# A change to a kernel

A Trainium2 kernel in raw Bass. Each change is traced through the code before it is run; then its result is given, and at the end why.

## The inputs

From the reference program:

~~~python
D_MODEL = 1024
BATCH = 1
SEQ = 256
DEPTH = 2
GRID_W = 64
RMS_EPS = 1e-6
LB_FLOOR = 1e-12
MASK_VALUE = -1e30
A_DK = 128
A_DV = A_DK
A_WIDTH = D_MODEL // 2
A_HEADS = A_WIDTH // A_DK
HGRN_CHUNK = 32
B_DH = 64
B_WIDTH = D_MODEL - A_WIDTH
B_HEADS = B_WIDTH // B_DH
NA_KR = 8
NA_KC = 16
C_CONFIGS = ((128, 1), (512, 4), (2048, 16))
C_GROUPS = len(C_CONFIGS)
C_DH = 64
C_WIDTH = D_MODEL // 2
C_HPG = C_WIDTH // C_DH
ATTN_BLOCK = 128
POOL_WINDOWS = (2, 4, 8, 16)
POOL_CH = D_MODEL - C_WIDTH
POOL_GC = POOL_CH // len(POOL_WINDOWS)
D_FF = ((8 * D_MODEL // 3 + 255) // 256) * 256
FFN_CONV = 3
EVEN_IN = 5 * A_WIDTH + 3 * B_WIDTH
ODD_IN = 3 * C_GROUPS * C_WIDTH + POOL_CH
MIX_W = D_MODEL
N_EVEN = (DEPTH + 1) // 2
N_ODD = DEPTH // 2
kernel_name = 'hybrid_hgrn2_natten_dilated_pool_encoder'
F32 = jnp.float32
_drawn_inputs = setup_inputs
def setup_inputs(seed: int = 0) -> dict:
    key = jax.random.key(seed)
    ks = jax.random.split(key, 20)
    nrm = lambda k, shape, s=1.0: s * jax.random.normal(k, shape, F32)
    return {
        'x': nrm(ks[0], (BATCH, SEQ, D_MODEL)),
        'c': nrm(ks[1], (BATCH, D_MODEL)),
        'ada_w': nrm(ks[2], (DEPTH, D_MODEL, 6 * D_MODEL), 0.5 * D_MODEL ** -0.5),
        'ada_b': nrm(ks[3], (DEPTH, 6 * D_MODEL), 0.02),
        'norm_mix_g': 1.0 + nrm(ks[4], (DEPTH, D_MODEL), 0.1),
        'norm_ffn_g': 1.0 + nrm(ks[5], (DEPTH, D_MODEL), 0.1),
        'even_w_in': nrm(ks[6], (N_EVEN, D_MODEL, EVEN_IN), D_MODEL ** -0.5),
        'even_w_out': nrm(ks[7], (N_EVEN, MIX_W, D_MODEL), MIX_W ** -0.5),
        'hgrn_lb_logits': nrm(ks[8], (N_EVEN, A_WIDTH)),
        'hgrn_norm_g': 1.0 + nrm(ks[9], (N_EVEN, A_DV), 0.1),
        'na_rpb': nrm(ks[10], (N_EVEN, B_HEADS, 2 * NA_KR - 1, 2 * NA_KC - 1), 0.1),
        'odd_w_in': nrm(ks[11], (N_ODD, D_MODEL, ODD_IN), D_MODEL ** -0.5),
        'odd_w_out': nrm(ks[12], (N_ODD, MIX_W, D_MODEL), MIX_W ** -0.5),
        'pool_w': nrm(ks[13], (N_ODD, len(POOL_WINDOWS), POOL_GC, POOL_GC), POOL_GC ** -0.5),
        'pool_scale': 1.0 + nrm(ks[14], (N_ODD, POOL_CH), 0.1),
        'ffn_w_up': nrm(ks[15], (DEPTH, D_MODEL, 2 * D_FF), D_MODEL ** -0.5),
        'ffn_conv_w': nrm(ks[16], (DEPTH, FFN_CONV, D_FF), FFN_CONV ** -0.5),
        'ffn_conv_b': nrm(ks[17], (DEPTH, D_FF), 0.02),
        'ffn_w_down': nrm(ks[18], (DEPTH, D_FF, D_MODEL), D_FF ** -0.5),
        'final_norm_g': 1.0 + nrm(ks[19], (D_MODEL,), 0.1),
    }
def setup_inputs(seed=0):
    import zlib
    import numpy as np
    out = dict(_drawn_inputs(seed))
    spreads = {}
    factors = {'hgrn_norm_g': 3.635, 'na_rpb': 8.0, 'pool_scale': 3.041, 'ffn_conv_b': 8.0}
    for name, (base, spread) in spreads.items():
        noise = np.random.default_rng([zlib.crc32(name.encode()), seed]).standard_normal(out[name].shape)
        drawn = base * np.exp(spread * noise) if base else spread * noise
        out[name] = __import__('jax').numpy.asarray(drawn.astype(out[name].dtype))
    for name, factor in factors.items():
        out[name] = (out[name] * factor).astype(out[name].dtype)
    return out
~~~

## The kernel

This version passes the check below. Parts that the changes do not touch are left out, as marked.

~~~python
from contextlib import ExitStack
from functools import partial
import numpy as np
import concourse.bass as bass
from concourse import mybir
ALU = mybir.AluOpType
ACT = mybir.ActivationFunctionType
AX_X = mybir.AxisListType.X
F32 = mybir.dt.float32
F32R = mybir.dt.float32r
I32 = mybir.dt.int32
P = 128
D = 1024
T = 256
KT = D // P
TT = T // P
# ... lines 17 to 20 left out
FT = D_FF // P
GRID_W, NA_KR, NA_KC = 64, 8, 16
NA_HEADS, DH = 8, 64
# ... lines 24 to 27 left out
SCALE = DH ** -0.5
UNIT = 2048
RAW = 4
SPLIT = 2
EI, EO, UP0, DN0, OI, OO, UP1, DN1, UNITS = (0, 16, 20, 42, 53, 73, 77, 99, 110)
# ... lines 33 to 40 stand in the diff
BETWEEN = tuple(range(7, 12))
def na_steps(p):
    return tuple(s for s in (2 * (p - NA_AT), 2 * (p - NA_AT) + 1) if 0 <= s < NA_STEPS)
ODD = (0, 2, 4, 6, 8, 10, 12, 14, 16, 18, 19, 1, 3, 5, 7, 9, 11, 13, 15, 17)
FIRST_HEADS, POOL_UNITS, LAST_SCORES = 9, 11, 17
# ... lines 46 to 51 left out
SB = 64
SMALL = 1 + LEVELS.index(SB)
# ... lines 54 to 58 left out
C_PICK = C_EPS + 1
C_HMEAN = C_PICK + 63
C_NAT = C_HMEAN + P
C_LVL = C_NAT + GRID_W
C_FLIP = C_LVL + (SMALL - 1) * SB
C_DIST = C_FLIP + P
C_INV = C_DIST + TT * ROW
C_ALL = C_INV + 4 * T
V_C, V_ADAB = 0, 8
V_NMIX, V_NFFN, V_FIN, V_PSC, V_LB, V_HG, V_CB = 104, 120, 136, 144, 148, 152, 153
V_CW = 197
# ... lines 70 to 108 left out
def encoder(nc, x, c, ada_w, ada_b, norm_mix_g, norm_ffn_g, even_w_in, even_w_out, hgrn_lb_logits, hgrn_norm_g,
            na_rpb, odd_w_in, odd_w_out, pool_w, pool_scale, ffn_w_up, ffn_conv_w, ffn_conv_b, ffn_w_down,
            final_norm_g, consts_in, out):
    with ExitStack() as ctx:
# ... lines 113 to 122 left out
        def sem(name):
            return ctx.enter_context(nc.semaphore(name))
        w_raw = sb("w_raw", [P, RAW, UNIT])
        at_w = place[0]
        w_hi = sb("w_hi", [P, SPLIT, UNIT], F32R)
        w_lo = sb("w_lo", [P, SPLIT, UNIT], F32R)
# ... lines 129 to 131 left out
        work = sb("work", [P, KT, T])
        consts = sb("consts", [P, C_ALL])
# ... lines 134 to 148 left out
        h_hi = sb("h_hi", [P, KT, T], F32R)
        h_lo = sb("h_lo", [P, KT, T], F32R)
        arena = place[0]
        assert arena + 69 * 1024 <= nc.sbuf_usable_end, (arena, nc.sbuf_usable_end)
        K = 1024
# ... lines 154 to 165 left out
        nbias = at("nbias", [P, NA_HEADS, 6, GRID_W], F32, arena + 32 * K)
# ... lines 167 to 192 left out
        pool_lo = at("pool_lo", [P, KT // 2, T], F32R, arena + 52 * K)
        late_home = [ada_raw[:, 0, :], ada_raw[:, 1, :], late_raw[:, 0, :], late_raw[:, 1, :]]
        late_slot = [j % 4 if j < 12 else j % 2 for j in range(24)]
        fin = work[:, 0:KT // 2, :].rearrange("p k t -> p (k t)").rearrange("p (k f) -> p k f", f=P)
        y_tok = at("y_tok", [P, TT, D], F32, arena + 52 * K)
# ... lines 198 to 204 stand in the diff
        mean_w = consts[:, C_MEAN:C_MEAN + P]
        hmean_w = consts[:, C_HMEAN:C_HMEAN + P]
        qT = ze[:, 0:2, :].rearrange("p u n -> p (u n)")
        fT = [ze[:, 2:4, :].rearrange("p u n -> p (u n)"), ze[:, 4:6, :].rearrange("p u n -> p (u n)")]
# ... lines 209 to 213 left out
        s_ident, s_const, s_x, s_rows = sem("s_ident"), sem("s_const"), sem("s_x"), sem("s_rows")
        bias_turned, bias_kept = sem("bias_turned"), sem("bias_kept")
        s_bias, s_odd, s_out = sem("s_bias"), sem("s_odd"), sem("s_out")
# ... lines 217 to 219 left out
        first_landed = [sem(f"first_landed{part}") for part in (0, 1)]
        spread_ready, y_ready, x_scaled, x_squared = sem("spread_ready"), sem("y_ready"), sem("x_scaled"), sem("x_squared")
        scale_gathered, scale_ready = sem("scale_gathered"), sem("scale_ready")
        w_landed = [sem(f"w_landed{i}") for i in range(RAW)]
        s_hi, s_lo, w_used = sem("s_hi"), sem("s_lo"), sem("w_used")
# ... lines 225 to 229 left out
        ada_used, acc_zeroed, mod_summed, mod_ready = sem("ada_used"), sem("acc_zeroed"), sem("mod_summed"), sem("mod_ready")
# ... lines 231 to 236 left out
        sq_added, half_used, sq_summed, fin_ready = sem("sq_added"), sem("half_used"), sem("sq_summed"), sem("fin_ready")
        z_evicted, x_updated, dve_chain = sem("z_evicted"), sem("x_updated"), sem("dve_chain")
        conv_mid, conv_taps, silu_ready, hid_ready, hid_hi_ready, hid_lo_ready = (
            sem("conv_mid"), sem("conv_taps"), sem("silu_ready"), sem("hid_ready"), sem("hid_hi_ready"),
# ... lines 241 to 247 stand in the diff
        wrapped = sem("wrapped")
        lb_diff, lb_exp, lb_ready, gate_act, gla_done, diag_taken, att_copied, att_ready = (
            sem("lb_diff"), sem("lb_exp"), sem("lb_ready"), sem("gate_act"),
            sem("gla_done"), sem("diag_taken"),
# ... lines 252 to 257 left out
        y_turned, y_copied = sem("y_turned"), [[sem(f"y_copied{t}{half}") for half in (0, 1)] for t in range(TT)]
# ... lines 259 to 280 left out
        def _(sp):
            def first_tile(k, half, landed):
                both = lambda a: a.rearrange("p (s n) -> p s n", s=2)[:, :, half * D // 2:(half + 1) * D // 2]
                sp.dma_start(both(ada_first[k]), both(ada_w[0, k * P:(k + 1) * P, 0:2 * D])).then_inc(landed[k], 16)
            sp.dma_start(rows_a[0:8, :], c.rearrange("o (k p) -> (o k) p", p=P)).then_inc(s_c, 16)
            sp.dma_start(consts[:, :C_HMEAN], consts_in[:, :C_HMEAN]).then_inc(s_ident, 16)
            first_tile(0, 0, lower_landed)
            sp.dma_start(x_tok[:], x.rearrange("b (t p) d -> p (b t) d", p=P)).then_inc(s_x, 16)
# ... lines 289 to 299 stand in the diff
            load_halves(1)
            for k in (2, 3, 4):
                first_tile(k, 1, upper_landed)
            load_halves(2)
            for k in (5, 6, 7):
                first_tile(k, 1, upper_landed)
            load_halves(3)
            def load(i, n, src, halves_of="k"):
                if not (isinstance(i, int) and 4 * i + n < RAW):
                    sp.wait_ge(s_lo, i * 8 + 2 * (n - RAW + 1))
                slot = n % RAW
                if halves_of == "k":
                    k = src.shape[1]
                    dst = w_raw[:, slot, :].rearrange("p (k n) -> p k n", k=k)
                    for part in (slice(0, k // 2), slice(k // 2, k)):
                        sp.dma_start(dst[:, part, :], src[:, part, :]).then_inc(w_landed[slot], 16)
                else:
                    dst = w_raw[:, slot, :].rearrange("p (k h n) -> p k h n", k=KT, h=2)
                    for h in (0, 1):
                        sp.dma_start(dst[:, :, h, :], src[:, :, h, :]).then_inc(w_landed[slot], 16)
            def columns(w):
                return w.rearrange("(k p) n -> p k n", p=P)
            def project(w, first, count, skip=0):
                stream(sp, first + skip, count - skip, 4,
                       lambda i, n: load(i, n, columns(w)[:, :, bass.ds(i * 1024 + (n - first) * 256, 256)]))
            def up(l, first):
                w = ffn_w_up[l].rearrange("(k p) (h n) -> p k h n", p=P, h=2)
                stream(sp, first, N_UP, 4,
                       lambda i, n: load(i, n, w[:, :, :, bass.ds(i * 512 + (n - first) * P, P)], "h"))
            def down(l, first):
                w = ffn_w_down[l].rearrange("(u k p) n -> u p k n", p=P, k=2)
                stream(sp, first, N_DN, 4, lambda i, n: load(i, n, w[bass.ds(i * 4 + (n - first), 1)]
                                                             .rearrange("u p k n -> p (u k) n")))
            def rest_tile(tile):
                sp.wait_ge(ada_used, ADA1 + tile - 1)
                k, q, slot = tile % KT, tile // KT, tile % 2
                sp.dma_start(ada_raw[:, slot, :], ada_w[0, k * P:(k + 1) * P, 2048 + q * 1024:3072 + q * 1024]).then_inc(
                    rest_landed[slot], 16)
            rpb_rows = 2 * NA_KC - 1
            def bias_rows(rr):
                first = (NA_KR - 1 - 2 - rr) * rpb_rows + NA_KC - 1 - (GRID_W - 1)
# ... lines 341 to 353 stand in the diff
                load(0, EO + n, columns(even_w_out[0])[:, :, n * 256:(n + 1) * 256])
                if n < N_EO - 1:
                    rest_tile(ADA1_POOL + n)
            sp.dma_start(consts[:, C_DIST:], consts_in[:, C_DIST:]).then_inc(s_odd, 16)
            sp.dma_start(poolw[:], pool_w[0].rearrange("g c d -> c g d")).then_inc(s_odd, 16)
            up(0, UP0)
            down(0, DN0)
            def late_tile(j):
                k, q, slot = j // 3, j % 3, late_slot[j]
                sp.wait_ge(ada_used, ADA3 + max([0] + [i + 1 for i in range(j) if late_slot[i] == slot]))
                sp.dma_start(late_home[slot], ada_w[1, k * P:(k + 1) * P, 2048 + q * 1024:3072 + q * 1024]).then_inc(
# ... lines 365 to 382 left out
            for half in (0, 1):
                for t in range(TT):
                    cols = slice(half * 512, (half + 1) * 512)
                    sp.wait_ge(y_copied[t][half], 1)
                    sp.dma_start(out[0, t * P:(t + 1) * P, cols], y_tok[:, t, cols]).then_inc(s_out, 16)
            sp.wait_ge(s_out, 16 * 2 * TT)
        @block.gpsimd
        def _(pool):
            def tile_in(l, k, q, slot, i2, t2):
                pool.wait_ge(ada_used, i2 * 2 + 2 * t2 + slot - 1)
                src = ada_w[l].rearrange("(k p) n -> k p n", p=P)[bass.ds(k, 1), :, q:q + 1024]
                pool.dma_start(ada_raw[:, slot, :], src.rearrange("k p n -> p (k n)")).then_inc(ada_landed[slot], 16)
# ... lines 395 to 424 left out
            pool.wait_ge(s_lo, 2 * (EO + 2))
# ... lines 426 to 436 left out
            pool.wait_ge(z_evicted, N_EI + POOL_UNITS)
            pool.wait_ge(s_odd, 32)
            pool.wait_ge(ada_used, ADA3 + 12)
# ... lines 440 to 454 left out
            for j in range(24, 32):
                pool.wait_ge(ada_used, ADA3 + j - 1)
# ... lines 457 to 461 left out
        def _(act):
            def split_hi(i, n, parts=(0, 1)):
                if isinstance(i, int) and n >= UNITS:
                    return
                if not isinstance(i, int) or n >= SPLIT:
                    act.wait_ge(w_used, i * 4 + n - SPLIT + 1)
                if isinstance(i, int) and n > 0 or not isinstance(i, int):
                    act.wait_ge(w_landed[n % RAW], (i + n // RAW + (1 if n % RAW else 0)) * 32)
                for half in parts:
                    if isinstance(i, int) and n == 0:
                        act.wait_ge(first_landed[half], 16)
                    part = slice(half * UNIT // 2, (half + 1) * UNIT // 2)
                    nc.scalar.activation(w_hi[:, n % SPLIT, part], w_raw[:, n % RAW, part], ACT.Copy).then_inc(s_hi, 1)
# ... lines 475 to 478 left out
            def rms(idx):
                act.wait_ge(norm_sum, idx)
                nc.scalar.activation(rcol[:, idx, :], aux[:, 0, 0:TT], ACT.Sqrt, bias=consts[:, C_EPS:C_EPS + 1]).then_inc(
# ... lines 482 to 487 left out
            def preload(func):
                nc.scalar.activation(table_sink[:], consts[:, C_EPS:C_EPS + 1], func)
            act.wait_ge(c_turned, 1)
            nc.scalar.activation(cact[:], aux[:, 1, 0:KT], ACT.Silu).then_inc(cact_ready, 1)
            act.wait_ge(s_x, 16)
            for t in range(TT):
                nc.scalar.activation(work[:, 4 * t:4 * t + 4, :].rearrange("p k n -> p (k n)"), x_tok[:, t, :], ACT.Square,
                                     accum_out=rcol[:, 0, t:t + 1]).then_inc(x_squared, 1)
            act.wait_ge(x_squared, TT)
            act.wait_ge(s_ident, 16)
            nc.scalar.activation(rcol[:, 0, :], rcol[:, 0, :], ACT.Sqrt, scale=1.0 / D,
                                 bias=consts[:, C_EPS:C_EPS + 1]).then_inc(rms_ready, 1)
            for b in range(4):
                act.wait_ge(x_turned, b + 1)
                nc.scalar.activation(xT[:, 2 * b:2 * b + 2, :].rearrange("p k t -> p (k t)"), big[:, b, :],
                                     ACT.Copy).then_inc(x_ready, 1)
            act.wait_ge(rstd_ready, 1)
            for t in range(TT):
                nc.scalar.activation(spread[:, t, :], ident, ACT.Copy, scale=rcol[:, 0, t:t + 1]).then_inc(spread_ready, 1)
            act.wait_ge(rows_turned, 1)
# ... lines 508 to 515 stand in the diff
                    act.wait_ge(half_ready if k < 4 else mod_ready, 1)
                    act.wait_ge(x_scaled, k + 1)
                    nc.scalar.activation(h_hi[:, k, :], work[:, k, :], ACT.Identity, bias=mods[:, 0, k:k + 1]).then_inc(h_hi_ready, 1)
            split_hi(0, 0, (0,))
            act.wait_ge(lower_gain, 1)
            scale_x(0, 2)
            shift_x(0, 2)
            scale_x(2, 4)
# ... lines 524 to 533 stand in the diff
                r = s - 3
                if 0 <= r < PAIRS:
                    act.wait_ge(attended, 2 * r + 2)
                    nc.scalar.activation(work[:, 4 + r // 2, (r % 2) * P:(r % 2 + 1) * P], aux[:, r % 2, 0:P],
                                         ACT.Copy).then_inc(out_placed, 1)
                r = s - 2
                if 0 <= r < PAIRS:
# ... lines 541 to 543 left out
                    nc.scalar.activation(npt[:, r % 2].rearrange("p b k -> p (b k)"), aux[:, r % 2, :], ACT.Copy).then_inc(
                        probs_kept, 2)
            def attend_scale(r):
                if 0 <= r < PAIRS:
# ... lines 548 to 550 left out
                    for b in (0, 1):
                        nc.scalar.activation(ns[:, 2 * (r % 2) + b, :], big[:, 2 + r % 2, b * T:(b + 1) * T], ACT.Copy,
                                             scale=pstat[:, r % 4, 2, b:b + 1]).then_inc(out_taken, 1)
            def attend_exp(s):
                if s < PAIRS:
                    act.wait_ge(shifted, 2 * s + 2)
                    for b in (0, 1):
                        nc.scalar.activation(big[:, 2 + s % 2, b * T:(b + 1) * T], big[:, 2 + s % 2, b * T:(b + 1) * T], ACT.Exp,
# ... lines 559 to 563 left out
                act.wait_ge(gate_act, 2 * d + 1)
                nc.scalar.activation(fT[d], fT[d], ACT.Sigmoid).then_inc(gate_act, 1)
            for p, u in enumerate(EVEN):
                n = EI + p
                act.wait_ge(w_used, n + 1)
# ... lines 569 to 578 stand in the diff
                    nc.scalar.activation(lbt[:, 1, :], lbt[:, 0, :], ACT.Exp).then_inc(lb_exp, 1)
                for s in na_steps(p)[1:]:
                    attend_exp(s)
                for s in na_steps(p + 1) if p < 10 else ():
                    attend_copies(s)
# ... lines 584 to 586 left out
                if p == 9:
                    act.wait_ge(bias_kept, NA_HEADS)
                    act.wait_ge(z_evicted, 10)
# ... lines 590 to 603 left out
                if p == 12:
                    act.wait_ge(z_evicted, 12)
                    nc.scalar.activation(qT, qT, ACT.Silu).then_inc(gate_act, 1)
                    act.wait_ge(gate_act, Q_ACTED)
                    for h in range(A_HEADS):
                        cols = slice(h * T, (h + 1) * T)
                        ins = nc.scalar.activation(qT[:, cols], qT[:, cols], ACT.Copy, scale=lbt[:, 5, h:h + 1])
                    ins.then_inc(gate_act, 1)
            act.wait_ge(z_evicted, N_EI)
            nc.scalar.activation(gT, gT, ACT.Silu).then_inc(gate_act, 1)
            act.wait_ge(gla_done, 3)
            nc.scalar.activation(diag[:], diag_banks[0].rearrange("p (b q) -> p b q", q=SB), ACT.Copy).then_inc(diag_taken, 1)
            preload(ACT.Sqrt)
            act.wait_ge(out_placed, STEPS // 2)
            nc.scalar.activation(h_hi[:, 4:8, :], work[:, 4:8, :], ACT.Copy).then_inc(h_hi_ready, 1)
# ... lines 619 to 627 left out
            nc.scalar.activation(flat[:, 0:2, P:T + P], aux[:, 0, :].rearrange("p (h n) -> p h n", h=2), ACT.Copy).then_inc(att_copied, 1)
            for b in (0, 1):
                act.wait_ge(gla_out, b + 1)
                nc.scalar.activation(o_sq[:, b * 512:(b + 1) * 512], big[:, b, :], ACT.Square).then_inc(gla_sq, 1)
            for b in (0, 1):
                act.wait_ge(gla_mean, b + 1)
                nc.scalar.activation(head_col[:, b, :], aux[:, b, 0:4], ACT.Sqrt,
                                     bias=consts[:, C_EPS:C_EPS + 1]).then_inc(gla_rms, 1)
            for b in (0, 1):
                act.wait_ge(gla_normed, b + 1)
                nc.scalar.activation(h_hi[:, 2 * b:2 * b + 2, :], work[:, 2 * b:2 * b + 2, :], ACT.Copy).then_inc(h_hi_ready, 1)
# ... lines 639 to 650 left out
            def ffn(l, first_up, first_down, idx):
                norm(idx, mods[:, l, 24:32])
                def up_step(i, n):
# ... lines 654 to 668 left out
                    nc.scalar.activation(hid_hi[:, bass.ds(i * 4 + u, 1), :].rearrange("p u n -> p (u n)"),
                                         hid[:, a, :], ACT.Copy).then_inc(hid_hi_ready, 1)
# ... lines 671 to 680 left out
            def dil_copy(r):
                if 0 <= r < STEPS:
# ... lines 683 to 685 left out
                    nc.scalar.activation(cpt[:, r % 2, :], aux[:, r % 2, 0:ROW], ACT.Copy).then_inc(probs_kept, 1)
# ... lines 687 to 690 left out
            def dil_place(j):
                act.wait_ge(attended, STEPS + 2 * j + 2)
                nc.scalar.activation(by_residue(work[:, j // 2, :])[:, 2 * (j % 2):2 * (j % 2) + 2, :],
                                     big[:, 2 + j % 2, 0:P].rearrange("p (r b) -> p r b", r=2),
                                     ACT.Copy).then_inc(out_placed, 1)
# ... lines 696 to 700 left out
            def heads_hi(half):
                act.wait_ge(out_placed, STEPS // 2 + 4 * (half + 1))
                nc.scalar.activation(h_hi[:, 2 * half:2 * half + 2, :], work[:, 2 * half:2 * half + 2, :],
                                     ACT.Copy).then_inc(h_hi_ready, 1)
            def odd_step(p):
                n, u, bank = OI + p, ODD[p], acc[:, p % 2, :]
                act.wait_ge(w_used, n + 1)
                if u < 14:
                    nc.scalar.activation(zo[:, u, :], bank, ACT.Copy, scale=SCALE if u < 6 else 1.0).then_inc(z_evicted, 1)
                elif u < 18:
# ... lines 711 to 716 left out
                    ins.then_inc(z_evicted, 1)
# ... lines 718 to 722 left out
            for p in range(N_OI):
# ... lines 724 to 746 left out
                if p == 3:
                    act.wait_ge(h_lo_ready, NORM_AT[2] + KT)
                    for to, frm in ((wrap_hi, h_hi), (wrap_lo, h_lo)):
                        nc.scalar.activation(to[:, :, 0:64], frm[:, :, 3 * 64:4 * 64].bitcast(F32),
                                             ACT.Copy).then_inc(wrapped, 1)
                        nc.scalar.activation(to[:, :, 64:128], frm[:, :, 0:64].bitcast(F32), ACT.Copy).then_inc(wrapped, 1)
# ... lines 753 to 773 left out
            nc.scalar.activation(rstd[:, 0:TT], big[:, 1, 0:TT], ACT.Sqrt, bias=consts[:, C_EPS:C_EPS + 1]).then_inc(rms_ready, 1)
# ... lines 775 to 780 left out
        def _(dve):
# ... lines 782 to 786 left out
            def split_lo(i, n, parts=(0, 1), each=1):
                if isinstance(i, int) and n >= UNITS:
                    return
                for half in parts:
                    part = slice(half * UNIT // 2, (half + 1) * UNIT // 2)
                    dve.wait_ge(s_hi, i * 8 + 2 * n + half + 1)
                    dve.tensor_tensor(w_lo[:, n % SPLIT, part], w_raw[:, n % RAW, part],
                                      w_hi[:, n % SPLIT, part].bitcast(F32), ALU.subtract).then_inc(s_lo, each)
            def add_tile(k, q, slot, i2, t2, landed=ada_landed, before=ADA1, apart=0, fresh=False):
                dve.wait_ge(ada_used, i2 * 2 + 2 * t2 + slot - apart)
# ... lines 797 to 800 left out
                if fresh:
                    dve.tensor_scalar(sums, ada_raw[:, slot, :], cact[:, 0:1], None, ALU.mult).then_inc(ada_used, 1)
                else:
                    dve.scalar_tensor_tensor(out=sums, in0=ada_raw[:, slot, :], scalar=cact[:, bass.ds(k, 1)], in1=sums,
                                             op0=ALU.mult, op1=ALU.add).then_inc(ada_used, 1)
# ... lines 806 to 808 left out
            def take_mods(e, l, first, count, bank):
                dve.wait_ge(mod_summed, e)
                at = 48 * l + first
                cols = slice(V_ADAB + at, V_ADAB + at + count)
                dve.tensor_tensor(mods[:].rearrange("p l n -> p (l n)")[:, at:at + count], bank[:, P:P + count],
                                  vecs[:, cols], ALU.add).then_inc(mod_ready, 1)
                dve.wait_ge(mod_ready, e + 1)
# ... lines 816 to 840 left out
            def mixed_lo(value, part, hi=None, lo=None):
                dve.wait_ge(h_hi_ready, value)
                dve.tensor_tensor(h_lo[:, part, :] if lo is None else lo, work[:, part, :],
                                  (h_hi[:, part, :] if hi is None else hi).bitcast(F32), ALU.subtract).then_inc(h_lo_ready, 1)
            dve.wait_ge(cact_ready, 1)
            def first_tile(k, half, landed, used):
# ... lines 847 to 849 left out
                if k == 0:
                    dve.tensor_scalar(sums, tile, cact[:, 0:1], None, ALU.mult).then_inc(ada_used, 1)
                elif k < KT - 1:
                    dve.wait_ge(ada_used, used)
                    dve.scalar_tensor_tensor(out=sums, in0=tile, scalar=cact[:, k:k + 1], in1=sums, op0=ALU.mult,
                                             op1=ALU.add).then_inc(ada_used, 1)
                else:
                    dve.wait_ge(ada_used, used)
# ... lines 858 to 860 left out
            def take_scale(half, done):
                part = slice(half * KT // 2, (half + 1) * KT // 2)
# ... lines 863 to 865 left out
                dve.tensor_tensor(mods[:, 0, rows], aux[:, 1, part], vecs[:, V_ADAB + rows.start:V_ADAB + rows.stop],
                                  ALU.add).then_inc(scale_ready, 1)
                dve.wait_ge(scale_ready, half + 1)
                dve.scalar_tensor_tensor(out=gain[:, 0, part], in0=mods[:, 0, rows], scalar=1.0,
                                         in1=vecs[:, V_NMIX + part.start:V_NMIX + part.stop], op0=ALU.add,
                                         op1=ALU.mult).then_inc(done, 1)
            def take_shift(half, gathered, done):
                part = slice(half * KT // 2, (half + 1) * KT // 2)
                dve.wait_ge(gathered, 1)
                dve.tensor_tensor(mods[:, 0, part], aux[:, 0, part], vecs[:, V_ADAB + part.start:V_ADAB + part.stop],
                                  ALU.add).then_inc(done, 1)
                dve.wait_ge(done, 1)
            def first_lo(first, last):
                for k in range(first, last):
                    dve.wait_ge(h_hi_ready, NORM_AT[0] + k + 1)
                    dve.scalar_tensor_tensor(out=h_lo[:, k, :], in0=work[:, k, :], scalar=mods[:, 0, k:k + 1],
                                             in1=h_hi[:, k, :].bitcast(F32), op0=ALU.add, op1=ALU.subtract).then_inc(h_lo_ready, 1)
            for k in range(KT):
                first_tile(k, 0, lower_landed, k)
# ... lines 885 to 892 stand in the diff
            first_tile(1, 1, upper_landed, KT + 1)
# ... lines 894 to 904 stand in the diff
                pooled = tile < ADA1_POOL
                add_tile(tile % KT, tile // KT, tile % 2, 0, (ADA1 + tile) // 2, ada_landed if pooled else rest_landed,
                         ADA1 if pooled else ADA1 + ADA1_POOL, fresh=tile % KT == 0)
            def keep_bias(first, last):
# ... lines 909 to 915 stand in the diff
                    a, h, e = p % 2, 2 * (p // 2), 2 - 2 * (p % 2)
                    dve.wait_ge(scored, 2 * p + 2)
                    if p >= 2:
                        dve.wait_ge(out_taken, 2 * p - 2)
                    for b in (0, 1):
                        half = slice(b * T, (b + 1) * T)
                        dve.scalar_tensor_tensor(out=big[:, 2 + a, half], in0=big[:, b, 0:T], scalar=SCALE, op0=ALU.mult,
                                                 op1=ALU.add, in1=nbias[:, h + b, e:e + 4, :].rearrange("p e c -> p (e c)")
                                                 ).then_inc(scores_read, 1)
                    dve.wait_ge(scores_read, 2 * p + 2)
                    dve.tensor_reduce(pstat[:, p % 4, 0, :], big[:, 2 + a, :].rearrange("p (b n) -> p b n", b=2), AX_X,
# ... lines 927 to 934 left out
            def dil_shift(s):
                h, t = 2 * (s // 4) + s % 2, s // 2 % 2
                col = C_DIST + t * ROW
                return dve.scalar_tensor_tensor(out=cs[s % 4], in0=consts[:, col:col + ROW], scalar=-slope(0, h),
# ... lines 939 to 945 stand in the diff
                    keep_bias(0, 4)
                if p == 4:
                    keep_bias(4, NA_HEADS)
                    dve.wait_ge(lb_exp, 1)
# ... lines 950 to 954 left out
                left = EVEN_TILES[p]
                for s in na_steps(p + 1):
                    attend_shift(s)
                    attend_norm(s - 1)
                    if s % 2 == 0 and p + SPLIT in BETWEEN:
                        split_lo(0, EI + p + SPLIT)
# ... lines 961 to 973 left out
            dve.wait_ge(z_evicted, N_EI)
            dve.wait_ge(own_ready, 1)
            def take_diag(s):
# ... lines 977 to 979 left out
                mask = consts[:, col:col + SB].bitcast(I32).unsqueeze(1)
# ... lines 981 to 1009 left out
            dve.tensor_copy(att[:, 2:4].rearrange("p h t n -> p h (t n)")[:, :, P:T + P],
                            aux[:, 1, :].rearrange("p (h n) -> p h n", h=2)).then_inc(att_ready, 1)
# ... lines 1012 to 1024 left out
            def head_scaled(b):
                dve.wait_ge(gla_gated, b + 1)
                dve.wait_ge(gla_spread, b + 1)
                dve.tensor_tensor(head_work(b), head_work(b), big[:, 2 + b, :], ALU.mult).then_inc(gla_normed, 1)
# ... lines 1029 to 1057 left out
            def late_tile(j):
                k, q = (j // 3, j % 3) if j < 24 else (j - 24, 3)
                dve.wait_ge(ada_used, ADA3 + j - (0 if j > 24 else 1))
# ... lines 1061 to 1071 left out
                ins.then_inc(ada_used, 1)
# ... lines 1073 to 1195 left out
            dve.reciprocal(rstd[:, 0:TT], rstd[:, 0:TT]).then_inc(rstd_ready, 1)
# ... lines 1197 to 1202 left out
        def _(pe):
            def three(dst, w, h, start, stop, swap=False):
                for n, (a, b) in enumerate(((w[0], h[0]), (w[0], h[1]), (w[1], h[0]))):
                    lhsT, rhs = (b, a) if swap else (a, b)
                    ins = pe.matmul(dst, lhsT, rhs, start=start and n == 0, stop=stop and n == 2, skip_group_check=True)
                return ins
            BREAKS = ((), (8,), (5, 10))
            def split_ready(i, per, n):
                pe.wait_ge(s_lo, i * (2 * per) + 2 * n + 2)
# ... lines 1212 to 1215 left out
            def feature_major(n, a, h_from=None, order=range(KT), per=1, beside=()):
                steps = [(k, g) for k in order for g in (0, 1)] if h_from is not None else \
                    [(k, g) for g in (0, 1) for k in range(KT)]
                for count, (k, g) in enumerate(steps):
                    if h_from is not None and count % (2 * per) == 0:
                        pe.wait_ge(h_lo_ready, h_from + count // (2 * per) + 1)
                    cols = slice(k * 256 + g * P, k * 256 + (g + 1) * P)
# ... lines 1223 to 1228 left out
            def token_major(n, a, order=None, beside=()):
                for t in range(TT):
                    for k in range(KT):
                        cols = slice(k * 256, (k + 1) * 256)
# ... lines 1233 to 1280 left out
            def last_of(n, a):
                for g in (0, 1):
                    if g:
                        pe.wait_ge(x_updated, (KT if n < OO else 3 * KT) - 2)
                    for k in range(KT):
                        cols = slice(k * 256 + g * P, k * 256 + (g + 1) * P)
# ... lines 1287 to 1298 left out
            def mod_sum(e, tiles, count, bank, blocks=range(32)):
                pe.wait_ge(ada_used, tiles)
# ... lines 1301 to 1306 left out
            pe.transpose(aux[:, 1, 0:KT], rows_a[0:8, :], ident[0:8, 0:8]).then_inc(c_turned, 1)
            def turn_x(b, by):
                for k in (2 * b, 2 * b + 1):
                    for t in range(TT):
                        to = (k % 2) * T + t * P
                        ins = by(big[:, b, to:to + P], x_tok[:, t, k * P:(k + 1) * P], t)
# ... lines 1313 to 1317 left out
            pe.transpose(aux[:, 0, 0:104], rows_a[:], ident[0:104, 0:104])
            pe.transpose(aux[:, 0, 104:197], rows_b[:], ident[0:93, 0:93])
            for l in (0, 1):
                at0 = V_CW + l * 3 * FT
                ins = pe.transpose(aux[:, 0, at0:at0 + 3 * FT], rows_c[:, l, :], ident[0:3 * FT, 0:3 * FT])
            ins.then_inc(rows_turned, 1)
            pe.wait_ge(spread_ready, TT)
            def normed_x(first, last):
                for b in range(first, last):
                    pe.wait_ge(x_ready, b + 1)
                    turn_x(b, lambda to, block, t: pe.matmul(to, block, spread[:, t, :], start=True, stop=True,
                                                             skip_group_check=True)).then_inc(y_ready, 1)
            def columns_of(first, blocks, bank):
                for g in blocks:
                    ins = pe.matmul(bank[:, g:g + 1], mod_acc[:, (first + g) * P:(first + g + 1) * P], one, start=True, stop=True,
# ... lines 1333 to 1345 stand in the diff
                    ins.then_inc(w_used, 1)
            normed_x(0, 3)
            pe.wait_ge(cact_ready, 1)
            pe.wait_ge(scale_summed, 1)
            columns_of(KT, range(4), aux[:, 1]).then_inc(scale_gathered, 1)
            pe.wait_ge(vecs_ready, 1)
            pe.wait_ge(ada_used, KT)
            columns_of(0, range(4), aux[:, 0]).then_inc(half_gathered, 1)
            half_unit(0, 0)
            normed_x(3, 4)
            half_unit(0, 1)
# ... lines 1357 to 1383 stand in the diff
                    ins = pe.matmul(big[:, b, 0:T], ze[lane, 10 + h // 4, cols + t * P:cols + (t + 1) * P],
                                    ze[lane, 12 + h // 4, cols:cols + T], start=True, stop=True)
                ins.then_inc(scored, 2)
            def turn_even(r):
# ... lines 1388 to 1390 left out
                for b in (0, 1):
                    for kt in range(TT):
                        ins = pe.transpose(aux[:, r % 2, b * T + kt * P:b * T + (kt + 1) * P],
                                           ns[:, 2 * (r % 2) + b, kt * P:(kt + 1) * P], ident)
                ins.then_inc(turned, 2)
            def out_even(r):
                if r == 0:
                    pe.wait_ge(z_evicted, NA_AT)
                pe.wait_ge(probs_kept, 2 * r + 2)
                h = 2 * (r // 2)
                for kt in range(TT):
# ... lines 1402 to 1406 left out
            S = A_HEADS * T
# ... lines 1408 to 1427 left out
            def across(s, c):
                h = LEVELS[s - 1]
                for hd in (2 * c, 2 * c + 1):
                    for b in range(T // (2 * h)):
                        for d in (0, 1):
# ... lines 1433 to 1435 left out
                            k0, q0 = (0 if d == 0 else 3) * S + hd * T + ktok, (2 if d == 0 else 1) * S + hd * T + qtok
                            to = aux[:, c, (hd % 2) * T + d * P:(hd % 2) * T + (d + 1) * P] if h == P else \
                                big[row:row + h, hd, t * T + qtok:t * T + qtok + h]
                            ins = pe.matmul(to, flat[:, k0:k0 + h], flat[:, q0:q0 + h], start=True, stop=True,
# ... lines 1440 to 1448 left out
            def part_of(n, u, ks, ready, first=False, last=False):
                split_ready(0, 2, n)
                pe.wait_ge(h_lo_ready, ready)
                for count, k in enumerate(ks):
                    for g in (0, 1):
                        cols = slice(k * 256 + g * P, k * 256 + (g + 1) * P)
                        ins = three(acc[:, u, g * T:(g + 1) * T], (w_hi[:, n % SPLIT, cols], w_lo[:, n % SPLIT, cols]),
                                    (h_hi[:, k, :], h_lo[:, k, :]), first and count == 0 and g == 0,
# ... lines 1457 to 1477 stand in the diff
                    token_major(n, p % 2, beside=beside)
                else:
                    feature_major(n, p % 2, beside=beside)
            pe.wait_ge(z_evicted, N_EI)
# ... lines 1482 to 1487 left out
            for s in range(2, GLA_STEPS):
# ... lines 1489 to 1497 left out
                elif s == 5:
                    pe.wait_ge(ada_used, ADA2)
# ... lines 1500 to 1515 left out
            def head_mean(b):
                pe.wait_ge(gla_sq, b + 1)
                for j in range(4):
                    at0 = b * 512 + j * P
# ... lines 1520 to 1530 left out
            pe.wait_ge(mod_ready, 2)
# ... lines 1532 to 1538 left out
            def ffn(l, first_up, first_down, idx):
                norm_sum_of_sums(idx, l)
                units(first_up, first_up, N_UP, feature_major, hid_ready, l * FT, h_from=NORM_AT[idx])
                def down_unit(i, n):
# ... lines 1543 to 1548 left out
                    for kk, g in order:
                        hk = bass.ds(i * 4 + (2 * u + kk), 1)
                        hh = [a[:, hk, :].rearrange("p u n -> p (u n)") for a in (hid_hi, hid_lo)]
                        cols = slice(kk * D + g * P, kk * D + (g + 1) * P)
# ... lines 1553 to 1575 left out
            def dil_scores(h, t):
# ... lines 1577 to 1582 left out
                for side in (0, 1):
                    tok0 = t * P + 64 * side
                    for block, g in enumerate((1, 2) if side == 0 else (2, 1)):
                        at0 = T + 64 * block
# ... lines 1587 to 1599 left out
            def dil_scored(s):
                if s == 8:
                    pe.wait_ge(z_evicted, N_EI + LAST_SCORES)
# ... lines 1603 to 1614 left out
            def dil_value(r):
                if r >= 0:
                    if r == 8:
                        pe.wait_ge(z_evicted, N_EI + N_OI)
# ... lines 1619 to 1671 left out
            def odd_part(u, ks, first=False, last=False):
                n = OO + u
                split_ready(0, 2, n)
                for count, k in enumerate(ks):
                    pe.wait_ge(h_lo_ready, MIX_AT[1] + (1 if k >= KT // 2 else 2 + k // 2))
                    for g in (0, 1):
                        cols = slice(k * 256 + g * P, k * 256 + (g + 1) * P)
# ... lines 1679 to 1755 left out
~~~

## The check

Each version is built for the chip and then run in the instruction-level simulator with its race detector on. The run must end, and the outputs must be finite and agree with the reference within bounds. A version can fail by a data race, a semaphore race, a deadlock, NaN or inf, wrong values, a read of memory that it has not written, or a refusal by the build. The simulator fills memory that was never written with NaN and refuses most reads of bytes that still belong to an earlier tile.

## Change 1, to the kernel above

~~~diff
--- before.py
+++ after.py
@@ -33,8 +33,8 @@
 N_EI, N_EO, N_UP, N_DN, N_OI, N_OO = 16, 4, FT, FT // 2, 20, 4
 ADA1, ADA2, ADA3, ADA4, ADAS = 16, 40, 64, 88, 96
 ADA1_POOL = 20
-EVEN_TILES = (0, 2, 2, 2, 2, 2, 2, 2, 2, 2, 2, 1, 1, 1, 1, 0)
-HALVED = 4
+EVEN_TILES = (0, 0, 2, 2, 2, 2, 2, 2, 2, 2, 2, 2, 2, 1, 1, 0)
+HALVED = 6
 EVEN = (10, 11, 12, 13, 14, 15, 2, 3, 4, 5, 0, 1, 6, 7, 8, 9)
 NA_AT, NA_STEPS = 6, 11
 GATES_SPLIT, F_SCALED, Q_ACTED, Q_SCALED, G_ACTED = 4, 5, 6, 7, 8
@@ -198,7 +198,7 @@
         acc = ctx.enter_context(nc.psum_tensor("acc", [P, 2, 512], F32))
         big = ctx.enter_context(nc.psum_tensor("big", [P, 4, 512], F32))
         aux = ctx.enter_context(nc.psum_tensor("aux", [P, 2, 512], F32))
-        halved_bank = [acc[:, 0], acc[:, 1], big[:, 0], big[:, 1]]
+        halved_bank = [acc[:, 0], acc[:, 1], big[:, 0], big[:, 1], big[:, 2], big[:, 3]]
         diag_banks = [aux[:, 0], None, big[:, 0], big[:, 1], big[:, 2], big[:, 3], aux[:, 1]]
         ident = consts[:, C_ID:C_ID + P]
         one = consts[:, C_PICK + 31:C_PICK + 32]
@@ -241,7 +241,7 @@
             sem("hid_lo_ready"))
         scores_read = sem("scores_read")
         scale_summed, half_gathered, half_ready = sem("scale_summed"), sem("half_gathered"), sem("half_ready")
-        lower_gain = sem("lower_gain")
+        lower_gain, y_kept = sem("lower_gain"), sem("y_kept")
         scored, shifted, exp_done, turned, probs_kept, attended, out_taken, out_turned, out_placed = (
             sem("scored"), sem("shifted"), sem("exp_done"), sem("turned"), sem("probs_kept"), sem("attended"),
             sem("out_taken"), sem("out_turned"), sem("out_placed"))
@@ -289,11 +289,13 @@
             for k in range(1, KT):
                 first_tile(k, 0, lower_landed)
             def load_halves(n):
+                if n >= RAW:
+                    sp.wait_ge(s_lo, 2 * (n - RAW + 1))
                 for part in (0, 1):
-                    u, k = EVEN[2 * (n % 2) + part], KT // 2 * (n // 2)
-                    dst = w_raw[:, n, part * UNIT // 2:(part + 1) * UNIT // 2].rearrange("p (k n) -> p k n", k=KT // 2)
+                    u, k = EVEN[2 * (n % 3) + part], KT // 2 * (n // 3)
+                    dst = w_raw[:, n % RAW, part * UNIT // 2:(part + 1) * UNIT // 2].rearrange("p (k n) -> p k n", k=KT // 2)
                     src = even_w_in[0].rearrange("(k p) n -> p k n", p=P)[:, k:k + KT // 2, u * 256:(u + 1) * 256]
-                    sp.dma_start(dst, src).then_inc(w_landed[n] if n else first_landed[part], 16)
+                    sp.dma_start(dst, src).then_inc(w_landed[n % RAW] if n else first_landed[part], 16)
             load_halves(0)
             for k in (0, 1):
                 first_tile(k, 1, upper_landed)
@@ -341,13 +343,14 @@
                 src = bass.AP(na_rpb.tensor, na_rpb.offset + first,
                               [[1, GRID_W], [(2 * NA_KR - 1) * rpb_rows, NA_HEADS], [1, RPB_RUN]])
                 sp.dma_start(nflip[rr * GRID_W:(rr + 1) * GRID_W, :, 0:RPB_RUN], src).then_inc(s_bias, 16)
+            sp.dma_start(consts[:, C_HMEAN:C_DIST], consts_in[:, C_HMEAN:C_DIST]).then_inc(s_const, 16)
+            sp.wait_ge(ada_used, ADA1)
+            bias_rows(0)
+            bias_rows(1)
+            load_halves(4)
+            load_halves(5)
             for p, u in list(enumerate(EVEN))[HALVED:]:
                 load(0, EI + p, columns(even_w_in[0])[:, :, u * 256:(u + 1) * 256])
-                if p == 4:
-                    sp.dma_start(consts[:, C_HMEAN:C_DIST], consts_in[:, C_HMEAN:C_DIST]).then_inc(s_const, 16)
-                    sp.wait_ge(ada_used, ADA1)
-                    bias_rows(0)
-                    bias_rows(1)
             for n in range(N_EO):
                 if n == N_EO - 1:
                     rest_tile(ADA1_POOL + n)
@@ -508,8 +511,9 @@
             nc.scalar.activation(vecs[:, 0:V_ALL], aux[:, 0, 0:V_ALL], ACT.Copy).then_inc(vecs_ready, 1)
             def scale_x(first, last):
                 for k in range(first, last):
-                    act.wait_ge(y_ready, k // 2 + 1)
-                    nc.scalar.activation(work[:, k, :], big[:, k // 2, (k % 2) * T:(k % 2 + 1) * T], ACT.Copy,
+                    act.wait_ge(*((y_ready, k // 2 + 1) if k < 4 else (y_kept, 2)))
+                    y = big[:, k // 2, (k % 2) * T:(k % 2 + 1) * T] if k < 4 else work[:, k, :]
+                    nc.scalar.activation(work[:, k, :], y, ACT.Copy,
                                          scale=gain[:, 0, k:k + 1]).then_inc(x_scaled, 1)
             def shift_x(first, last):
                 for k in range(first, last):
@@ -524,10 +528,16 @@
             shift_x(2, 4)
             split_hi(0, 0, (1,))
             split_hi(0, 1)
+            for b in (2, 3):
+                act.wait_ge(y_ready, b + 1)
+                nc.scalar.activation(work[:, 2 * b:2 * b + 2, :].rearrange("p k t -> p (k t)"), big[:, b, :],
+                                     ACT.Copy).then_inc(y_kept, 1)
             split_hi(0, 2)
+            split_hi(0, 3, (0,))
             act.wait_ge(gain_ready, 1)
             scale_x(4, 6)
             shift_x(4, 6)
+            split_hi(0, 3, (1,))
             scale_x(6, KT)
             shift_x(6, KT)
             def attend_copies(s):
@@ -569,10 +579,11 @@
                 if p >= HALVED:
                     nc.scalar.activation(ze[:, u, :], acc[:, p % 2, :], ACT.Copy).then_inc(z_evicted, 1)
                 elif p >= HALVED // 2:
+                    act.wait_ge(y_kept, 2)
                     for part in (0, 1):
                         q = 2 * (p - HALVED // 2) + part
                         nc.scalar.activation(ze[:, EVEN[q], :], halved_bank[q], ACT.Copy).then_inc(z_evicted, 1)
-                if p:
+                if p >= 2:
                     split_hi(0, n + SPLIT)
                 if p == 2:
                     act.wait_ge(lb_diff, 1)
@@ -885,8 +896,8 @@
                 if k == 2:
                     reciprocal_rms(0)
             take_scale(0, lower_gain)
+            split_lo(0, 0, (0,))
             take_shift(0, half_gathered, half_ready)
-            split_lo(0, 0, (0,))
             first_lo(0, KT // 2)
             first_tile(0, 1, upper_landed, KT)
             split_lo(0, 0, (1,))
@@ -894,11 +905,14 @@
             split_lo(0, 1)
             for k in range(2, KT):
                 first_tile(k, 1, upper_landed, KT + k)
-            split_lo(0, 2, (0,))
+                if k == 4:
+                    split_lo(0, 2)
             take_scale(1, gain_ready)
-            split_lo(0, 2, (1,))
+            split_lo(0, 3, (0,))
             take_shift(1, mod_gathered, mod_ready)
-            first_lo(KT // 2, KT)
+            first_lo(KT // 2, KT // 2 + 2)
+            split_lo(0, 3, (1,))
+            first_lo(KT // 2 + 2, KT)
             logits = vecs[:, V_LB:V_LB + A_HEADS]
             dve.tensor_tensor(lbt[:, 0, :], logits, logits, ALU.subtract).then_inc(lb_diff, 1)
             def add_first(tile):
@@ -909,7 +923,7 @@
                 for b in range(first, last):
                     dve.wait_ge(bias_turned, b + 1)
                     mask = consts[:, C_NAT:C_NAT + GRID_W].unsqueeze(1).to_broadcast([P, 6, GRID_W])
-                    dve.tensor_tensor(nbias[:, b], big[:, b % 4, 0:6 * GRID_W].rearrange("p (e c) -> p e c", c=GRID_W), mask,
+                    dve.tensor_tensor(nbias[:, b], aux[:, b % 2, 0:6 * GRID_W].rearrange("p (e c) -> p e c", c=GRID_W), mask,
                                       ALU.add).then_inc(bias_kept, 1)
             def attend_shift(p):
                 if p < PAIRS:
@@ -939,7 +953,7 @@
                                                 in1=big[:, s % 2, 0:ROW], op0=ALU.mult, op1=ALU.add)
             tiles = iter(range(ADA2 - ADA1))
             for p in range(N_EI):
-                if p and p + SPLIT < N_EI and p + SPLIT not in BETWEEN:
+                if p >= 2 and p + SPLIT < N_EI and p + SPLIT not in BETWEEN:
                     split_lo(0, EI + p + SPLIT)
                 if p == 3:
                     dve.wait_ge(s_const, 16)
@@ -1333,13 +1347,18 @@
                                     skip_group_check=True)
                 return ins
             def half_unit(n, part):
-                q, k0 = 2 * (n % 2) + part, KT // 2 * (n // 2)
+                q, k0 = 2 * (n % 3) + part, KT // 2 * (n // 3)
                 pe.wait_ge(s_lo, 2 * n + part + 1)
                 for k in range(k0, k0 + KT // 2):
                     pe.wait_ge(h_lo_ready, NORM_AT[0] + k + 1)
-                    for g in (0, 1):
-                        at0 = part * UNIT // 2 + (k - k0) * 256 + g * P
-                        cols = slice(at0, at0 + P)
+                    at0 = part * UNIT // 2 + (k - k0) * 256
+                    for t in range(TT) if q >= 4 else ():
+                        ins = three(halved_bank[q][:, t * T:(t + 1) * T],
+                                    (w_hi[:, n % SPLIT, at0:at0 + T], w_lo[:, n % SPLIT, at0:at0 + T]),
+                                    (h_hi[:, k, t * P:(t + 1) * P], h_lo[:, k, t * P:(t + 1) * P]), k == 0 and t == 0,
+                                    k == KT - 1, swap=True)
+                    for g in (0, 1) if q < 4 else ():
+                        cols = slice(at0 + g * P, at0 + (g + 1) * P)
                         ins = three(halved_bank[q][:, g * T:(g + 1) * T], (w_hi[:, n % SPLIT, cols], w_lo[:, n % SPLIT, cols]),
                                     (h_hi[:, k, :], h_lo[:, k, :]), k == 0 and g == 0, k == KT - 1)
                 if part:
@@ -1357,27 +1376,26 @@
             pe.wait_ge(x_scaled, 4)
             half_unit(1, 0)
             half_unit(1, 1)
+            pe.wait_ge(y_kept, 2)
+            half_unit(2, 0)
+            half_unit(2, 1)
             pe.wait_ge(scale_ready, 1)
             pe.wait_ge(scale_summed, 2)
             columns_of(KT, range(4, KT), aux[:, 1]).then_inc(scale_gathered, 1)
             pe.wait_ge(half_ready, 1)
             pe.wait_ge(ada_used, ADA1)
             columns_of(0, range(4, KT), aux[:, 0]).then_inc(mod_gathered, 1)
-            for n in (2, 3):
-                for part in (0, 1):
-                    half_unit(n, part)
             def turn_bias(first, last):
                 for b in range(first, last):
-                    if b >= 4:
-                        pe.wait_ge(bias_kept, b - 3)
+                    if b >= 2:
+                        pe.wait_ge(bias_kept, b - 1)
                     run = nflip[:, b, :]
                     windows = bass.AP(run.tensor, run.offset, [run.ap[0], [2 * NA_KC - 1, 6], [1, GRID_W]])
-                    pe.matmul(big[:, b % 4, 0:6 * GRID_W], consts[:, C_FLIP:C_FLIP + P], windows, start=True,
+                    pe.matmul(aux[:, b % 2, 0:6 * GRID_W], consts[:, C_FLIP:C_FLIP + P], windows, start=True,
                               stop=True).then_inc(bias_turned, 1)
             def score_even(p):
                 h, t = 2 * (p // 2), p % 2
-                if p:
-                    pe.wait_ge(scores_read, 2 * p)
+                pe.wait_ge(*((scores_read, 2 * p) if p else (z_evicted, HALVED)))
                 cols = (h // 2 % 2) * T
                 for b in (0, 1):
                     lane = slice(b * DH, (b + 1) * DH)
@@ -1457,21 +1475,21 @@
                                     last and count == len(ks) - 1)
                 if last:
                     ins.then_inc(w_used, 1)
-            def first_bias():
-                pe.wait_ge(s_const, 16)
-                pe.wait_ge(s_bias, 16 * 2)
-                pe.wait_ge(z_evicted, HALVED)
-                turn_bias(0, 4)
-            def second_bias():
-                turn_bias(4, NA_HEADS)
+            half_unit(3, 0)
+            half_unit(3, 1)
+            half_unit(4, 0)
+            pe.wait_ge(mod_ready, 1)
+            pe.wait_ge(s_const, 16)
+            pe.wait_ge(s_bias, 16 * 2)
+            turn_bias(0, 2)
+            half_unit(4, 1)
+            turn_bias(2, 4)
+            half_unit(5, 0)
+            turn_bias(4, 6)
+            half_unit(5, 1)
+            turn_bias(6, NA_HEADS)
             for p, u in list(enumerate(EVEN))[HALVED:]:
-                if p == NA_AT:
-                    pe.wait_ge(bias_kept, NA_HEADS)
                 n, beside = EI + p, tuple(partial(neighbours, s) for s in na_steps(p))
-                if p == HALVED:
-                    beside = (first_bias,)
-                if p == HALVED + 1:
-                    beside = (second_bias,)
                 split_ready(0, 2, n)
                 pe.wait_ge(z_evicted, p - 1 if p >= HALVED + 2 else p - HALVED + 1)
                 if u in (6, 7, 14, 15):
~~~

### Trace

1. Diff, hunk by hunk.
- `EVEN_TILES` shifts its tiles later, `HALVED` goes from 4 to 6.
- `halved_bank` gains `big[:, 2]` and `big[:, 3]`; new semaphore `y_kept`.
- `load_halves(n)` covers n = 0..5, with slot `n % RAW` and a wait on `s_lo`.
- SP: the consts and bias loads move ahead of `load_halves(4)` and `(5)`; `load` starts at p=6.
- ACT: `big[2..3]` copied to `work[4:8]`, which `scale_x` reads for k≥4; `split_hi(0, 3)` moves before the p loop; evictions start at p=3.
- DVE: `split_lo` calls reordered; `keep_bias` reads `aux[b % 2]`; the loop's `split_lo` starts at p=2.
- PE: `half_unit` splits by 3, with a token-major arm for q≥4; bias turns go through `aux`, between half units; `score_even(0)` waits on `z_evicted`; the p==NA_AT wait on `bias_kept` is gone.

2. `EVEN_TILES`: 11 twos at p=2..12, then 1, 1, gives 24 = ADA2 − ADA1. Do tiles 20 and 21, now both at p=12, arrive? `rest_tile(20)` follows `load(0, 16)`, which needs `s_lo` ≥ 26; `rest_tile(21)` follows `load(0, 17)`, needing 28. At the top of p=12 DVE has split unit 14, so `s_lo` can reach 30. The `ada_used` waits are 35 and 36; 20 tiles done by the end of p=11 give 36. Tile 22 needs `s_lo` 30. All are met without later work.

3. Weight slots. `load_halves(4)` waits `s_lo` ≥ 2 (unit 0 split), `load_halves(5)` waits 4, `load(0, 6)` waits 6: each frees its slot. Landing counts: unit 0 uses `first_landed`, so unit 4 wants `w_landed[0]` ≥ 32, which `load_halves(4)` gives. Unit 5 wants 64 on slot 1 (units 1 and 5), unit 6 wants 64 on slot 2, unit 8 wants 64 on slot 0 (4 and 8). All agree.

4. SP order: the consts load and bias rows now precede load 4, behind `sp.wait_ge(ada_used, ADA1)`. The dropped predecessor wait was `s_lo` ≥ 2; DVE issues `split_lo(0, 0)` before its last first tile, so `ada_used` 16 covers it. Could DVE's 16 need unit 4? In the k loop only `split_lo(0, 2)` stands before tiles 5..7, and unit 2 is loaded earlier on SP without a wait. No cycle there.

5. Start-up chain. `split_lo(0, 2)` needs `s_hi` 6. ACT reaches `split_hi(0, 2)` after the two `y_kept` copies, which need `y_ready` 4; PE runs `normed_x(3, 4)` right after `half_unit(0, 0)`. It also needs `w_used` 1, from `half_unit(0, 1)`: `s_lo` 2 and `h_lo_ready` 4, both issued by DVE earlier. `split_hi(0, 3, (0,))` needs `w_used` 2 from `half_unit(1, 1)`, whose `s_lo` 4 comes before the k loop. PE then takes `half_unit(2, ...)` with `s_lo` 5 and 6, and only then `scale_gathered`, which `take_scale(1, ...)` awaits after `split_lo(0, 2)`. The chain runs forward.

6. Second norm half. DVE `split_lo(0, 3, (0,))` wants `s_hi` 7, issued by ACT before its `gain_ready` wait. `take_shift(1, ...)` gets `mod_gathered` from PE (`half_ready`, `ada_used` 16). `first_lo(4, 6)` follows `shift_x(4, 6)`; `split_lo(0, 3, (1,))` wants 8, which ACT issues next; then `first_lo(6, 8)`. The interleaving matches on both engines.

7. `work[4:8]`: is the copy ordered before the in-place scaling? `act.wait_ge(y_kept, 2)` stands before it. The earlier Square writes into `work` were waited through `x_squared`. The copy's shapes are 2×256 against 512.

8. PSUM `big[2]`, `big[3]`: PE waits `y_kept` 2 before `half_unit(2, 0)`, so ACT's reads are done. Who else writes them before eviction? `attend_shift(0)` writes `big[2]` after `scored` 2, which follows `score_even(0)`'s wait on `z_evicted` 6, the last eviction at p=5. `big[0]`, `big[1]` likewise are overwritten only after that wait.

9. Numbers of `half_unit`: n=0..2 give k0=0, n=3..5 give k0=4; q is 0/1, 2/3, 4/5 in both passes. q=4,5 are EVEN units 14 and 15, exactly those in `u in (6, 7, 14, 15)`, beside the `token_major` branch. With `swap=True` the 128 tokens of h are stationary and 256 weight columns move, so each t fills 256 columns. Only k=0, t=0 carries start; as the Trainium skill says, that clears the whole bank's written bits, so t=1's first matmul overwrites and later ones add. Other banks' starts in between do not touch these. Half unit n=5 carries no start and adds.

10. Loop hand-off. ACT p=0, 1 only wait. p=2: `w_used` 3, `split_hi(0, 4)`. p=3: `w_used` 4 (unit 3), evicts `acc`, splits 5. p=4: `w_used` 5, evicts `big[0..1]`, splits 6. p=5: evicts `big[2..3]`, making `z_evicted` 6. DVE p=2 splits 4, p=3 splits 5 then `keep_bias(0, 4)`, p=4 splits 6 then `keep_bias(4, NA_HEADS)`. PE: `half_unit(4, 1)` needs 10 (DVE p=2), `turn_bias(2, 4)` needs `bias_kept` 1 and 2, `half_unit(5, ...)` needs 11 and 12 (before `keep_bias` at p=3), `turn_bias(4, 6)` needs 3 and 4, `turn_bias(6, 8)` needs 5 and 6 (DVE p=4, whose unit 6 split needs only `w_used` 5). Nothing circular. PE p=6, 7, 8 want `z_evicted` 1, 2, 7, which match the `acc` bank to be reused.

11. `aux`: could `turn_bias(0, 2)` overwrite modulation sums? `pe.wait_ge(mod_ready, 1)` comes after DVE's read of `aux[0]`, and the `aux[1]` read precedes it on DVE with its own wait. Bias b waits `bias_kept` b−1, the keeper of b−2 in the same bank. 384 columns fit. The consts operand is covered by `s_const` on PE and DVE.

12. The removed wait on `bias_kept` 8. Its old job included freeing `big`; bias no longer lives there. For `nbias`: `attend_shift(0)` reads heads 0 and 1; PE had waited 6 before `scored`. Heads 6 and 7 are read at s=6, after DVE waited on `scores_read` of its own later instructions; VectorE's queue is strict FIFO and its DRAIN starts the next op after the pipe empties, so those keepers are done. The attention's first overwrite of `aux` in `turn_even(0)` needs `ns`, which ACT makes from DVE's shifted scores, later than every keeper. The waits of `turn_even` itself are in left-out lines, but its operand chain demands this order.

13. Weighing: no fault stands. The riskiest access is `half_unit(2, 0)` writing `big[2]`, closed by `pe.wait_ge(y_kept, 2)` on one side and by `score_even(0)`'s `z_evicted` wait on the other. Residual doubt lies in the removed `bias_kept` wait and left-out lines. The version is forecast to pass.

Verdict before the run: it passes the check (chance of passing: 86 in 100).

### Result

The version passed the check. It also gave the right result on a Trainium2 chip.

## Why change 1 passed

A near version failed with a data race:

~~~text
PsumBankConflict: PSUM bank conflict (core 0): DVE WRITE(big) and the earlier Activation READ(big) both use PSUM bank 4, partitions 0-31, and nothing orders them: the earlier instruction is Activation instruction #49 and engine DVE is only synchronized with Activation instructions through #48.
Prior Instruction I-943 : ACT Activation wait:S[y_kept]>=2 out=[dt.float32@ze_87_set+7168:[[8192, 128], [1, 512]]] in=[dt.float32@big_set+1024:[[2048, 128], [1, 512]], 0, 1, 0] func=ActivationFunctionType.Copy  update:S[z_evicted]++1
[cut]
~~~

From that version to this one:

~~~diff
--- before.py
+++ after.py
@@ -1352,7 +1352,12 @@
                 for k in range(k0, k0 + KT // 2):
                     pe.wait_ge(h_lo_ready, NORM_AT[0] + k + 1)
-                    for g in (0, 1):
-                        at0 = part * UNIT // 2 + (k - k0) * 256 + g * P
-                        cols = slice(at0, at0 + P)
+                    at0 = part * UNIT // 2 + (k - k0) * 256
+                    for t in range(TT) if q >= 4 else ():
+                        ins = three(halved_bank[q][:, t * T:(t + 1) * T],
+                                    (w_hi[:, n % SPLIT, at0:at0 + T], w_lo[:, n % SPLIT, at0:at0 + T]),
+                                    (h_hi[:, k, t * P:(t + 1) * P], h_lo[:, k, t * P:(t + 1) * P]), k == 0 and t == 0,
+                                    k == KT - 1, swap=True)
+                    for g in (0, 1) if q < 4 else ():
+                        cols = slice(at0 + g * P, at0 + (g + 1) * P)
                         ins = three(halved_bank[q][:, g * T:(g + 1) * T], (w_hi[:, n % SPLIT, cols], w_lo[:, n % SPLIT, cols]),
                                     (h_hi[:, k, :], h_lo[:, k, :]), k == 0 and g == 0, k == KT - 1)
@@ -1391,6 +1396,5 @@
             def score_even(p):
                 h, t = 2 * (p // 2), p % 2
-                if p:
-                    pe.wait_ge(scores_read, 2 * p)
+                pe.wait_ge(*((scores_read, 2 * p) if p else (z_evicted, HALVED)))
                 cols = (h // 2 % 2) * T
                 for b in (0, 1):
~~~

The easiest place to break was `big[:, 2]` and `big[:, 3]`. With `HALVED` at 6 they hold half units q=4 and 5, evicted by ACT at p=5, yet `attend_shift(0)` on VectorE writes its shifted scores to `big[:, 2]`. The line that orders the two is in `score_even`: `pe.wait_ge(*((scores_read, 2 * p) if p else (z_evicted, HALVED)))`. All six evictions finish before the first scores, and `attend_shift(0)` waits `scored` 2.

The near version had only `if p:` there. Its message names the ACT read: `big_set+1024` is `big[:, 2]` and `ze_87_set+7168` is unit 14, so q=4. The DVE write carries no id; it is likely `attend_shift(0)`. PE's loop wait at p=6 asks only `z_evicted` 1, so it does not cover the fifth eviction. ACT #48, as far as DVE was synchronized, is likely the last split of unit 6 at p=4.

Before the change, `halved_bank` stopped at `big[:, 1]`, and `first_bias` waited `z_evicted` at `HALVED` before attention began.

Rule, from the message and the Trainium skill's PSUM page: two engines on one bank and quadrant must be ordered, reads included. The near version's effect on a chip is not run.

The trace in hindsight. Step 8 decided it: it names `attend_shift(0)` writing `big[2]` and the `z_evicted` 6 wait, which is exactly what the near version lacked. One ground is false, in step 12: "its DRAIN starts the next op after the pipe empties, so those keepers are done". The Trainium skill's VectorE page says the DRAIN does not make a same-engine read-after-write safe. For heads 6 and 7 the better ground is the same step's own: VectorE had waited on `scores_read` from later instructions of its strict FIFO queue. Step 4 is loosely worded: only the bias rows stand behind `sp.wait_ge(ada_used, ADA1)`, and the consts load is issued before that wait. Step 12 also admits that the waits of `turn_even` are left out and rests on its operand chain. The pass settles, in the checker, the doubt over the removed `bias_kept` wait.

To carry over. When more PSUM banks become accumulators for an earlier phase, find the next phase's first writer of each bank and check that its wait chain reaches the count of that bank's own eviction, not just the count for the first banks reused.
